# A change to a kernel

A Trainium2 kernel in Tile. Each change is traced through the code before it is run; then its result is given, and at the end why.

## The inputs

From the reference program:

~~~python
D_MODEL = 1024
BATCH = 1
SEQ = 512
DEPTH = 2
N_MIXERS = 4
D_FF = 2816
EPS = 1e-6
S5_GROUP = 16
S5_GROUPS = D_MODEL // S5_GROUP
S5_STATE = 64
DT_MIN = 1e-3
DT_MAX = 1e-1
CONV_W = 31
GM_CHUNK = 128
GM_E = 2 * D_MODEL
GM_HEADS = 8
HEAD_DIM = 64
AT_HEADS = D_MODEL // HEAD_DIM
PATTERNS = ((128, 1), (512, 4), (2048, 16))
N_PATTERNS = len(PATTERNS)
BLOCK = 128
NUM_BUCKETS = 32
MAX_DISTANCE = 2048
kernel_name = "hybrid_interleaved_s5_conv_gmlp_dilated_attn"
~~~

The reference program's inputs, by name, type and shape:

~~~text
x: float32 [1, 512, 1024]
norm_pre: float32 [2, 3, 1024]
norm_post: float32 [2, 3, 1024]
ffn_w1: float32 [2, 2, 1024, 2816]
ffn_w3: float32 [2, 2, 1024, 2816]
ffn_w2: float32 [2, 2, 2816, 1024]
rel_bias: float32 [32, 48]
s5_w_in: float32 [1, 1024, 1024]
s5_a_re: float32 [1, 64, 64]
s5_a_im: float32 [1, 64, 64]
s5_log_dt: float32 [1, 64]
s5_b_re: float32 [1, 64, 64, 16]
s5_b_im: float32 [1, 64, 64, 16]
s5_c_re: float32 [1, 64, 16, 64]
s5_c_im: float32 [1, 64, 16, 64]
s5_d: float32 [1, 1024]
s5_w_glu: float32 [1, 1024, 1024]
s5_b_glu: float32 [1, 1024]
s5_w_out: float32 [1, 1024, 1024]
cv_w_in: float32 [1, 1024, 2048]
cv_b_in: float32 [1, 2048]
cv_dw: float32 [1, 31, 1024]
cv_dw_b: float32 [1, 1024]
cv_ln_g: float32 [1, 1024]
cv_ln_b: float32 [1, 1024]
cv_w_out: float32 [1, 1024, 1024]
cv_b_out: float32 [1, 1024]
gm_w_in: float32 [0, 1024, 4096]
gm_b_in: float32 [0, 4096]
gm_ln_g: float32 [0, 2048]
gm_ln_b: float32 [0, 2048]
gm_w_s: float32 [0, 8, 128, 128]
gm_b_s: float32 [0, 8, 128]
gm_w_out: float32 [0, 2048, 1024]
gm_b_out: float32 [0, 1024]
at_w_qkv: float32 [0, 1024, 9216]
at_w_out: float32 [0, 1024, 1024]
~~~

## The kernel

This version passes the check below. Parts that the changes do not touch are left out, as marked.

~~~python
from contextlib import ExitStack
import concourse.bass as bass
import concourse.tile as tile
from concourse import mybir
from concourse._compat import with_exitstack
F32 = mybir.dt.float32
F32R = mybir.dt.float32r
AF = mybir.ActivationFunctionType
ALU = mybir.AluOpType
P = 128
T = 512
NK = 8
NF = 22
EPS_SUM = 1024e-6
V_PRE, V_POST, V_BGLU, V_CBIN, V_DWB, V_LNG, V_LNB, V_CBOUT, V_DW = 0, 48, 96, 104, 120, 128, 136, 144, 152
CONV_W = 31
ND = 9
C_METHOD = "DGDGTTTX"
X_TAPS = 20
BUD_D = (5, 9, 9, 9, 18, 18)
BUD_G = (7, 7, 7, 7, 12, 12)
@with_exitstack
def trunk(ctx: ExitStack, tc: tile.TileContext, h, plan):
    nc = tc.nc
    PE, ACT, DVE, POOL = nc.tensor, nc.scalar, nc.vector, nc.gpsimd
    ctx.enter_context(tc.manual_schedule())
    cpool = ctx.enter_context(tc.tile_pool(name="cpool", bufs=1))
    pages = ctx.enter_context(tc.tile_pool(name="pages", bufs=39))
    rawp = ctx.enter_context(tc.tile_pool(name="rawp", bufs=3))
    statp = ctx.enter_context(tc.tile_pool(name="statp", bufs=2))
    tmpp = ctx.enter_context(tc.tile_pool(name="tmpp", bufs=5))
    psp = ctx.enter_context(tc.tile_pool(name="psp", bufs=8, space=bass.MemoryType.PSUM))
    count = [0]
    def nm(s):
        count[0] += 1
        return f"{s}{count[0]}"
    def page(dt=F32R):
        return pages.tile([P, 2, T], dt, tag="pg", name=nm("pg"))
    def flat(v):
        return v.rearrange("p a b -> p (a b)")
    def tmp():
        return tmpp.tile([P, T], F32, tag="tmp", name=nm("tmp"))
    def psum():
        return psp.tile([P, T], F32, tag="ps", name=nm("ps"))
    x = cpool.tile([P, NK, T], F32, name="x")
    vec = cpool.tile([P, h["vec"].shape[1]], F32, name="vec")
    gsc = cpool.tile([P, 96], F32, name="gsc")
    ones = cpool.tile([P, P], F32, name="ones")
    eps = cpool.tile([P, 1], F32, name="eps")
    lng = cpool.tile([P, 8], F32, name="lng")
    units = [h[name][i] for name, i in plan["units"]]
    NU = len(units)
    raws, halves = {}, {}
    ptr = {"dma": 0, "split": 0}
    lo_engine = [DVE]
    def w_dma(n):
        while ptr["dma"] <= min(n, NU - 1):
            r = rawp.tile([P, 1024], F32, tag="raw", name=nm("raw"))
            nc.sync.dma_start(out=r, in_=units[ptr["dma"]])
            raws[ptr["dma"]] = r
            ptr["dma"] += 1
    def want(n):
        while ptr["split"] <= min(n, NU - 1):
            u = ptr["split"]
            w_dma(u)
            r = raws.pop(u)
            hi, lo = page(), page()
            hv, lv = hi.rearrange("p a b -> p (a b)"), lo.rearrange("p a b -> p (a b)")
            ACT.copy(hv, r)
            lo_engine[0].tensor_tensor(lv, r, hv.bitcast(F32), op=ALU.subtract)
            halves[u] = tuple(v.rearrange("p (k m) -> p k m", m=P) for v in (hv, lv))
            ptr["split"] += 1
            w_dma(u + 3)
    def mm3(out, u, s, xh, xl, start, stop):
        hi, lo = halves[u]
        PE.matmul(out, lhsT=hi[:, s, :], rhs=xh, start=start, stop=False)
        PE.matmul(out, lhsT=hi[:, s, :], rhs=xl, start=False, stop=False)
        PE.matmul(out, lhsT=lo[:, s, :], rhs=xh, start=False, stop=stop)
    def stat(acc):
        ps = psum()
        PE.matmul(ps[:, : acc.shape[1]], lhsT=ones, rhs=acc, start=True, stop=True)
        return ps[:, : acc.shape[1]]
    def rsqrt_steps(ps, y):
        n = y.shape[1]
        y0, u = tmp()[:, :n], tmp()[:, :n]
        ACT.activation(y0, ps, AF.Abs_reciprocal_sqrt, bias=eps)
        return [
            lambda: DVE.scalar_tensor_tensor(u, y0, -0.5, y0, op0=ALU.mult, op1=ALU.mult),
            lambda: DVE.scalar_tensor_tensor(u, ps, EPS_SUM, u, op0=ALU.add, op1=ALU.mult),
            lambda: DVE.scalar_tensor_tensor(y, u, 1.5, y0, op0=ALU.add, op1=ALU.mult),
        ]
    def rsqrt(ps, y):
        for f in rsqrt_steps(ps, y):
            f()
    def stat_tile():
        return statp.tile([P, T], F32, tag="acc", name=nm("acc"))
    def y_tile():
        return statp.tile([P, T], F32, tag="y", name=nm("y"))
    bg = {q: [] for q in "DEKTQP"}
    def pump(q, n=1):
        while n and bg[q]:
            if next(bg[q][0], StopIteration) is StopIteration:
                bg[q].pop(0)
            else:
                n -= 1
    def flush():
        while any(bg.values()):
            for q in "DEQKTP":
                pump(q)
    FULL = slice(0, T)
    HALVES = (slice(0, T // 2), slice(T // 2, T))
    def split_hi(k, cs, xn, pre, acc2):
        ACT.activation(xn[k][:, 0, cs], x[:, k, cs], AF.Copy, scale=gsc[:, pre + k : pre + k + 1])
        if k == 0:
            ACT.activation(acc2[:, cs], x[:, k, cs], AF.Square)
        else:
            sq = tmp()
            ACT.activation(sq[:, cs], x[:, k, cs], AF.Square)
            POOL.tensor_tensor(acc2[:, cs], acc2[:, cs], sq[:, cs], op=ALU.add)
    def split_lo(k, cs, xn, pre):
        g = gsc[:, pre + k : pre + k + 1]
        DVE.scalar_tensor_tensor(
            xn[k][:, 1, cs], x[:, k, cs], g, xn[k][:, 0, cs].bitcast(F32), op0=ALU.mult, op1=ALU.subtract
        )
    def entry_step(k, cs, xn, u0, ps4, outs=range(4)):
        for j in outs:
            mm3(ps4[j][:, cs], u0 + j, k, xn[k][:, 0, cs], xn[k][:, 1, cs], k == 0, k == NK - 1)
    def start(pre):
        xn = [page() for _ in range(NK)]
        acc2 = stat_tile()
        ps4 = [psum() for _ in range(4)]
        want(1)
        for k in range(NK):
# ... lines 134 to 142 left out
    def entry_norm(e):
        ps = stat(e["acc2"])
        e["y"] = y_tile()
        rsqrt(ps, e["y"])
    def proj(u0, nk, rhs, post, nl, pre, xn, bias=None, lead=None):
        acc, acc2 = stat_tile(), stat_tile()
        hp = [page(F32) for _ in range(4)]
        hs = [hp[m // 2][:, m % 2, :] for m in range(NK)]
        un = u0 + nk
        def unit(m, k):
            return u0 + (m * nk + k) // 8, (m * nk + k) % 8
        def product(m, k, ps, cs):
            u, s = unit(m, k)
            mm3(ps, u, s, rhs[k][:, 0, cs], rhs[k][:, 1, cs], k == 0, k == nk - 1)
        def evac(m, ps, cs):
            b = 0.0 if bias is None else bias[:, m : m + 1]
            if m == 0:
                ACT.activation(acc[:, cs], ps, AF.Square, bias=b)
            else:
                sq = tmp()
                ACT.activation(sq[:, cs], ps, AF.Square, bias=b)
                DVE.tensor_tensor(acc[:, cs], acc[:, cs], sq[:, cs], op=ALU.add)
        def copy(m, ps, cs):
            if bias is None:
                DVE.tensor_copy(hs[m][:, cs], ps)
            else:
                DVE.tensor_scalar(hs[m][:, cs], ps, bias[:, m : m + 1], None, op0=ALU.add)
        if lead is not None:
            want(unit(3, nk - 1)[0])
            ps4 = [psum() for _ in range(4)]
            for s in range(2 * nk + 2):
                ck = lead(s)
                if ck:
                    for m in range(4):
                        product(m, ck[1], ps4[m][:, ck[0]], ck[0])
            want(unit(4, nk - 1)[0])
            for m in range(4):
                evac(m, ps4[m], FULL)
                copy(m, ps4[m], FULL)
        pend = None
        for m in range(0 if lead is None else 4, NK - nl):
            ps = psum()
            for k in range(nk):
                if k == 0 or unit(m, k)[1] == 0:
                    want(min(unit(m, k)[0] + 2, un - 1))
                product(m, k, ps, FULL)
                if k == 1 and pend:
                    evac(*pend)
                    copy(*pend)
# ... lines 192 to 197 left out
        want(un - 1)
        if pre is not None:
            want(un + 2)
        ACT.preload_act_table(AF.Abs_reciprocal_sqrt)
        last = range(NK - nl, NK)
        A, B = HALVES
        n = T // 2
        y = y_tile()
        for m in last:
            ps = psum()[:, :n]
            for k in range(nk):
                product(m, k, ps, A)
            evac(m, ps, A)
            copy(m, ps, A)
        psb = {}
        for i, (m, k) in enumerate((m, k) for m in last for k in range(nk)):
            if i == 8:
                sa = stat(acc[:, A])
                if pre is not None:
                    want(un + 3)
                rsqrt(sa, y[:, A])
            if k == 0:
                psb[m] = psum()[:, :n]
            product(m, k, psb[m], B)
            if k == nk - 1 and m != NK - 1:
                evac(m, psb[m], B)
                copy(m, psb[m], B)
        pb = psb[NK - 1]
        todo = [(cs, k) for cs in HALVES for k in range(NK)]
        ps4 = [psum() for _ in range(4)] if pre is not None else None
        ts = {}
        def scaled(cs, k):
            ts[cs.start, k] = t = tmp()
            DVE.tensor_tensor(t[:, cs], hs[k][:, cs], y[:, cs], op=ALU.mult)
        def added(cs, k):
            t = ts.pop((cs.start, k))
            DVE.scalar_tensor_tensor(
                x[:, k, cs], t[:, cs], gsc[:, post + k : post + k + 1], x[:, k, cs], op0=ALU.mult, op1=ALU.add
            )
            if pre is not None:
                split_hi(k, cs, xn, pre, acc2)
            else:
                (nc.sync, nc.scalar)[k % 2].dma_start(out=h["out"][:, k, cs], in_=x[:, k, cs])
        side = []
        for s in range(len(todo) + 2):
            if s < len(todo):
                scaled(*todo[s])
            if side:
                side.pop(0)()
            if 1 <= s <= len(todo):
                added(*todo[s - 1])
            if s >= 2 and pre is not None:
                cs, k = todo[s - 2]
                split_lo(k, cs, xn, pre)
# ... lines 252 to 255 left out
            if s == 4:
                sb = stat(acc[:, B])
                side = rsqrt_steps(sb, y[:, B])
        return {"xn": xn, "ps": ps4, "acc2": acc2, "u": un} if pre is not None else None
    def ffn(e, post, pre, new_xn=None):
        u0, xn = e["u"], e["xn"]
        g = []
        def evac(m, pa, pb):
            y = e["y"]
            a, b = tmp(), tmp()
            DVE.tensor_tensor(a, pa, y, op=ALU.mult)
            ACT.activation(a, a, AF.Silu)
            DVE.tensor_tensor(b, pb, y, op=ALU.mult)
            DVE.tensor_tensor(a, a, b, op=ALU.mult)
            t = page()
            ACT.copy(t[:, 0, :], a)
            DVE.tensor_tensor(t[:, 1, :], a, t[:, 0, :].bitcast(F32), op=ALU.subtract)
            g.append(t)
        pend = None
        for m in range(2, NF):
            pump("Q")
            pa, pb = psum(), psum()
            for j, ps in enumerate((pa, pb)):
                want(u0 + 2 * m + j)
                for k in range(NK):
                    mm3(ps, u0 + 2 * m + j, k, xn[k][:, 0, :], xn[k][:, 1, :], k == 0, k == NK - 1)
                    if m == 2 and j == 0 and k == 4:
                        entry_norm(e)
                    if j == 1 and k == 3:
                        pump("K")
            if m == 2:
# ... lines 287 to 296 left out
            pump("Q", 1 + m % 2)
            lo_engine[0] = POOL if bg["D"] and not bg["E"] else DVE
        evac(*pend)
        return proj(u0 + 2 * NF, NF, g, post, 1, pre, g[:NK])
    if any(k == "s5" for k, _ in plan["subs"]):
        drp = ctx.enter_context(tc.tile_pool(name="drp", bufs=1, space=bass.MemoryType.DRAM))
        tab_d = drp.tile([8, P, 3584], F32, name="tab_d")
        f_d = drp.tile([256, P], F32, name="f_d")
        u_d = drp.tile([8, P, T], F32, name="u_d")
        y_d = drp.tile([8, P, T], F32, name="y_d")
        m4 = cpool.tile([P, 32], F32, name="m4")
    def s5_params(tb, F):
        scr = [page(F32).rearrange("p a (b n) -> p (a b) n", n=32) for _ in range(2)]
        ident = tmp()[:, :P]
        prm = tmp()[:, :96]
        nc.sync.dma_start(out=prm, in_=h["s5p"])
        nc.sync.dma_start(out=ident, in_=h["ident"])
        ar, ai, ldt = (prm[:, 32 * i : 32 * i + 32] for i in range(3))
        free = [s[:, j, :] for s in scr for j in range(32)]
        def new():
            return free.pop()
        def tt(a, b, op, o=None):
            o = new() if o is None else o
            DVE.tensor_tensor(o, a, b, op=op)
            return o
        def ts(a, c, op, c2=None, op2=None, o=None):
            o = new() if o is None else o
            if op2 is None:
                DVE.tensor_scalar(o, a, c, None, op0=op)
            else:
                DVE.tensor_scalar(o, a, c, c2, op0=op, op1=op2)
            return o
        def stt(a, c, b, op, op2, o=None):
            o = new() if o is None else o
            DVE.scalar_tensor_tensor(o, a, c, b, op0=op, op1=op2)
            return o
        M, A, S = ALU.mult, ALU.add, ALU.subtract
        MAGIC = 12582912.0
        def rnd(v):
            ts(v, MAGIC, A, o=v)
            return ts(v, MAGIC, S, o=v)
        def give(*vs):
            free.extend(vs)
        def exp(v, o):
            c = ts(v, -104.0, ALU.max, 89.0, ALU.min)
# ... lines 342 to 392 left out
        def cmul(a, b, o):
            t1, t2 = tt(a[0], b[0], M), tt(a[1], b[1], M)
            t3, t4 = tt(a[0], b[1], M), tt(a[1], b[0], M)
            tt(t1, t2, S, o=o[0])
            tt(t3, t4, A, o=o[1])
            give(t1, t2, t3, t4)
            return o
# ... lines 400 to 403 left out
        tt(dt, ai, M, o=v)
        cs, sn = new(), new()
# ... lines 406 to 421 left out
        tt(mag, cs, M, o=a1[0])
        tt(mag, sn, M, o=a1[1])
# ... lines 424 to 428 left out
        tt(mag, mag, M, o=mag)
        tt(mag, mag, M, o=m4)
# ... lines 431 to 433 left out
        tt(den, t2, A, o=den)
        DVE.reciprocal(den, den)
        f = (new(), new())
        tt(nr, ar, M, o=f[0])
        tt(a1[1], ai, M, o=t2)
        tt(f[0], t2, A, o=f[0])
        tt(a1[1], ar, M, o=f[1])
        tt(nr, ai, M, o=t2)
        tt(f[1], t2, S, o=f[1])
        tt(f[0], den, M, o=f[0])
        tt(f[1], den, M, o=f[1])
# ... lines 445 to 452 left out
        yield
        ft = tmp()[:, :256].rearrange("p (a c) -> p a c", a=2)
        for a in range(2):
            ps = psum()
            PE.transpose(ps[:, :P], F[:, a * P : a * P + P], ident)
            DVE.tensor_copy(ft[:, a, :], ps[:, :P])
        nc.sync.dma_start(out=f_d.rearrange("(a r) c -> r a c", a=2), in_=ft)
        yield
    def s5_turn(tb):
        H = page(F32).rearrange("p r (q c) -> p r q c", c=16)
# ... lines 463 to 473 left out
        for i in range(8):
            E = page(F32).rearrange("p r (q c) -> p r q c", q=4)
# ... lines 476 to 488 left out
    def s5_in():
        M, A, S = ALU.mult, ALU.add, ALU.subtract
        def load(i):
            bt, fb = page(F32), page(F32)
            nc.sync.dma_start(out=flat(bt), in_=h["s5b"][i, :, :1024])
            for t in range(4):
                src = f_d[t * 64 + i * 8 : t * 64 + i * 8 + 8, :].rearrange("r c -> (r c)")
                nc.sync.dma_start(out=flat(fb)[32 * t : 32 * t + 32, :], in_=src.partition_broadcast(32))
            return bt, fb
# ... lines 498 to 510 left out
    def s5_ops(tb, F):
        M, A, S = ALU.mult, ALU.add, ALU.subtract
        Fv = F.rearrange("p (t i r q) -> p t i r q", t=4, i=8, r=2)
        quads = lambda z: z.rearrange("p (q k g) -> p q k g", q=4, k=4)
        def load(i):
            cb = page(F32)
            nc.sync.dma_start(out=flat(cb)[:, :640], in_=h["s5b"][i, :, 1024:])
            return flat(cb)[:, :640].rearrange("p (n q g) -> p n q g", n=5, q=4)
        def kernels(i, v, qm, bx, ps):
            for q in range(4):
                for r in range(2):
                    PE.matmul(
                        ps[:, q * P : q * P + P],
                        lhsT=bx[:, r, q * P : q * P + P],
                        rhs=qm[:, r, q].rearrange("p k g -> p (k g)"),
                        start=r == 0,
                        stop=r == 1,
                    )
            bg["T"].append(toeplitz(i, v, bx, ps))
            yield
        def toeplitz(i, v, bx, ps):
            mm = bx[:, 0, :]
            DVE.memset(mm, 0.0)
            mv, pv = quads(mm), quads(ps)
            for t in range(4):
                s = slice(32 * t, 32 * t + 32)
                DVE.tensor_copy(mv[s, :, t:4, :], pv[s, :, 0 : 4 - t, :])
                DVE.tensor_tensor(mv[s, :, t, :], mv[s, :, t, :], v[s, 4], op=A)
            nc.sync.dma_start(out=tab_d[i, :, 3072:3584], in_=mm)
            yield
        nxt = load(0)
        for i in range(8):
            v, nxt = nxt, load(i + 1) if i < 7 else None
            qm, wk = page(F32).rearrange("p r (q k g) -> p r q k g", q=4, k=4), flat(page(F32))
            w, w2 = wk[:, :T], tmp()
            q4 = wk[:, T : T + 256].rearrange("p (r q g) -> p r q g", r=2, q=4)
            bb = wk[:, T + 256 :].rearrange("p (r q g) -> p r q g", r=2, q=4)
            pows = {n: tb[n][:, 4 * i : 4 * i + 4, :] for n in ("ar", "ai", "nar", "nai")}
            for r, (n0, n1) in enumerate((("ar", "nai"), ("nai", "nar"))):
                for o, ks in ((qm[:, r], slice(0, 4)), (q4[:, r].unsqueeze(2), slice(4, 5))):
                    nk = ks.stop - ks.start
                    t = (w, w2)[r][:, : 128 * nk].rearrange("p (q k g) -> p q k g", q=4, k=nk)
                    c0, c1 = (v[:, j].unsqueeze(2).to_broadcast([P, 4, nk, 32]) for j in (0, 1))
                    w0, w1 = (pows[n][:, :, ks].unsqueeze(3).to_broadcast([P, 4, nk, 32]) for n in (n0, n1))
                    eng = (DVE, POOL)[r]
                    eng.tensor_tensor(o, c0, w0, op=M)
# ... lines 557 to 574 left out
            for r in range(2):
                ACT.copy(quads(bx[:, r]), bb[:, r].unsqueeze(2).to_broadcast([P, 4, 4, 32]))
            bg["K"].append(kernels(i, v, qm, bx, psum()))
            yield
    def s5_prep():
        def params():
            p0, p1 = (flat(page(F32)) for _ in range(2))
            F, tb = p0[:, 640:896], {}
            for j, n in enumerate(("ar", "ai", "nar", "nai")):
                tb[n] = p0[:, 160 * j : 160 * j + 160].rearrange("p (q k) -> p q k", k=5)
            for j, n in enumerate(("er", "ei")):
                tb[n] = p1[:, 224 * j : 224 * j + 224].rearrange("p (j q) -> p j q", j=7)
            tb["turn"] = lambda: bg["E"].append(s5_turn(tb))
            yield from s5_params(tb, F)
            bg["Q"].append(s5_ops(tb, F))
            bg["P"].append(s5_in())
        bg["D"].append(params())
    def s5(e, post, pre):
        u0, xn = e["u"], e["xn"]
        M, A, D = ALU.mult, ALU.add, ALU.subtract
        tabs, wk, st, yf, yhl = {}, {}, {}, {}, {}
        yfp = [None] * 4
        quad = lambda v: v.rearrange("p (q c) -> p q c", q=4)
        def load(i, parts):
            if i > 7:
                return
            for a in parts:
                v = page(F32)
                n = 512 if a == 3 else 1024
                nc.sync.dma_start(out=flat(v)[:, :n], in_=tab_d[i, :, 1024 * a : 1024 * a + n])
                tabs.setdefault(i, {})[a] = v.rearrange("p r (q s) -> p r q s", q=4)
        def stack(i):
            if i > 7:
                return
            u, mu = tmp(), tabs[i][3]
            DVE.tensor_tensor(u, banks.pop(i), e["y"], op=M)
            nc.sync.dma_start(out=u_d[i], in_=u)
            src = u_d[i].rearrange("(q f) (t c) -> t f q c", q=4, t=4)
            for t in range(4):
                nc.sync.dma_start(out=mu[32 * t : 32 * t + 32, 1], in_=src[t])
        def inputs(i):
            p, mu = tabs[i][0], tabs[i][3]
            wk[i] = [quad(psum()) for _ in range(2)]
            for r, b in enumerate(wk[i]):
                for j in range(4):
                    PE.matmul(b[:, j, :], lhsT=p[:, r, j, :], rhs=mu[:, 1, j, :], start=True, stop=True)
        def turn(i):
            b0, b1 = wk[i]
            c, s = tabs[i][2][:, 0], tabs[i][2][:, 1]
            X, Y = (page(F32).rearrange("p r (q c) -> p r q c", q=4) for _ in range(2))
# ... lines 625 to 629 left out
            POOL.tensor_tensor(X[:, 1], X[:, 1], Y[:, 1], op=D)
            cf = tmp()
            POOL.memset(quad(cf)[:, :, 0:1], 0.0)
            ACT.copy(quad(cf)[:, :, 1:], m4[:, 4 * i : 4 * i + 4].unsqueeze(2).to_broadcast([P, 4, P - 1]))
            wk[i] = X, Y, cf
        def scan(i):
# ... lines 636 to 642 left out
            S = page(F32).rearrange("p r (q c) -> p r q c", q=4)
# ... lines 644 to 647 left out
        def back(i):
            X, Y, cf = wk.pop(i)
            S = st[i]
            n = P - 1
            c, s = (tabs[i][2][:, r, :, :n] for r in range(2))
            DVE.tensor_tensor(S[:, 1, :, 1:], Y[:, 0, :, :n], s, op=M)
            POOL.tensor_tensor(S[:, 1, :, 1:], S[:, 1, :, 1:], Y[:, 1, :, :n], op=A)
            DVE.tensor_tensor(X[:, 0, :, :n], Y[:, 0, :, :n], c, op=M)
            DVE.tensor_tensor(S[:, 0, :, 1:], X[:, 0, :, :n], X[:, 1, :, :n], op=D)
        def outputs(i):
            p, q, E, mu = (tabs[i][a] for a in range(4))
            del tabs[i]
            S = st.pop(i)
            ps = psum()
            for j in range(4):
                o = ps[:, j * P : j * P + P]
                PE.matmul(o, lhsT=mu[:, 0, j, :], rhs=mu[:, 1, j, :], start=True, stop=False)
                PE.matmul(o, lhsT=q[:, 0, j, :], rhs=S[:, 0, j, :], start=False, stop=False)
                PE.matmul(o, lhsT=q[:, 1, j, :], rhs=S[:, 1, j, :], start=False, stop=True)
            ys = tmp()
            ACT.activation(ys, ps, AF.Gelu_apprx_tanh)
            dst = y_d[i].rearrange("(q f) (t c) -> t f q c", q=4, t=4)
# ... lines 670 to 675 left out
        def parts(i):
            if i < 0:
                return
            t = page()
            ACT.copy(t[:, 0, :], yf[i])
            DVE.tensor_tensor(t[:, 1, :], yf[i], t[:, 0, :].bitcast(F32), op=D)
            yhl[i] = t
        banks = {j: e["ps"][j] for j in range(4)}
        def win(j, norm=False):
            want(u0 + j + 1)
            banks[j] = psum()
            for k in range(NK):
                mm3(banks[j], u0 + j, k, xn[k][:, 0, :], xn[k][:, 1, :], k == 0, k == NK - 1)
                if norm and k == 4:
                    entry_norm(e)
        g0 = u0 + 8
        g4 = []
        def glu_step(k):
            if k < 0:
                return
            if k == 0:
                g4.extend(psum() for _ in range(4))
            for j in range(4):
                mm3(g4[j], g0 + j, k, yhl[k][:, 0, :], yhl[k][:, 1, :], k == 0, k == NK - 1)
# ... lines 700 to 722 left out
            load(i, (1,))
            load(i + 3, (3,))
            stack(i + 3)
            back(i - 1)
            scan(i)
            if i == 2:
                want(g0 + 3)
            glu_step(i - 3)
            outputs(i - 1)
        parts(5)
        back(7)
        glu_step(5)
        outputs(7)
        parts(6)
        glu_step(6)
        parts(7)
        glu_step(7)
        ACT.preload_act_table(AF.Sigmoid)
        z = []
        def gate(j, ps):
            sg = tmp()
            ACT.activation(sg, ps, AF.Sigmoid, bias=vec[:, V_BGLU + j : V_BGLU + j + 1])
            DVE.tensor_tensor(sg, sg, yf[j], op=M)
            t = page()
            ACT.copy(t[:, 0, :], sg)
            DVE.tensor_tensor(t[:, 1, :], sg, t[:, 0, :].bitcast(F32), op=D)
            z.append(t)
        want(g0 + 4)
        for j in range(4):
            gate(j, g4[j])
        for j in range(4, 8):
            want(g0 + j + 1)
            ps = psum()
            for k in range(NK):
                mm3(ps, g0 + j, k, yhl[k][:, 0, :], yhl[k][:, 1, :], k == 0, k == NK - 1)
            gate(j, ps)
        return proj(u0 + 16, NK, z, post, 2, pre, [page() for _ in range(NK)])
    if any(k == "conv" for k, _ in plan["subs"]):
        drc = ctx.enter_context(tc.tile_pool(name="drc", bufs=1, space=bass.MemoryType.DRAM))
        z_d = drc.tile([8, P, T], F32, name="z_d")
        c_d = drc.tile([8, P, T], F32, name="c_d")
    def conv(e, post, pre):
        u0, xn = e["u"], e["xn"]
        M, A, S = ALU.mult, ALU.add, ALU.subtract
        nat = lambda v: v.rearrange("p (c t) -> p t c", t=4)
        per = lambda v: v.rearrange("p (t c) -> p t c", t=4)
        quad = lambda v: v.rearrange("p (q c) -> p q c", q=4)
        cp = [page(F32) for _ in range(4)]
        cs = [cp[i // 2][:, i % 2, :] for i in range(NK)]
        sums, kp = page(F32), page(F32)
        s1, s2, nk = sums[:, 0, :], sums[:, 1, :], kp[:, 0, :]
        zs, ops = {}, {}
        queue = {"D": [], "G": []}
        fin = []
        def dw(i, w):
            return vec[:, V_DW + 31 * i + w : V_DW + 31 * i + w + 1]
        def gate(i, pa, pb):
            y = e["y"]
            a, b = tmp(), tmp()
            DVE.tensor_tensor(b, pb, y, op=M)
            ACT.activation(b, b, AF.Sigmoid, bias=vec[:, V_CBIN + 8 + i : V_CBIN + 9 + i])
            DVE.tensor_tensor(a, pa, y, op=M)
            bi = vec[:, V_CBIN + i : V_CBIN + i + 1]
            if C_METHOD[i] == "T":
                DVE.scalar_tensor_tensor(a, a, bi, b, op0=A, op1=M)
                nc.sync.dma_start(out=z_d[i], in_=a)
                z = pages.tile([P, 4, P + 8], F32, tag="pg", name=nm("pg"))
                POOL.memset(z[:, :, 0:8], 0.0)
                src = z_d[i].rearrange("(q f) (t c) -> t f q c", q=4, t=4)
                for t in range(4):
                    nc.sync.dma_start(out=z[32 * t : 32 * t + 32, :, 8:], in_=src[t])
                zs[i] = z
                return
            z = flat(page(F32))
            POOL.memset(z[:, 0:32], 0.0)
            DVE.scalar_tensor_tensor(nat(z[:, 32:544]), per(a), bi, per(b), op0=A, op1=M)
            n = {"D": CONV_W, "G": 0, "X": X_TAPS}[C_METHOD[i]]
            fp = flat(page(F32)) if n else None
            f = [fp[:, :T], fp[:, T:]] if n else None
            if n:
                queue["D"].append(taps_dve(i, z, n, f))
            if n < CONV_W:
                queue["G"].append(taps_pool(i, z, n, f))
        def total(i, a, b, eng):
            eng.tensor_tensor(per(cs[i]), nat(a), nat(b), op=A)
            fin.append(lambda: shifted(i))
        def taps_dve(i, z, n, acc):
            last = n < CONV_W
            for w in range(n):
                v = z[:, 2 + w : 2 + w + T]
                a = acc[w % 2]
                if w == 0 and last:
                    DVE.scalar_tensor_tensor(nat(a), nat(v), dw(i, w), per(nk), op0=M, op1=A)
                elif w == 0:
                    DVE.tensor_scalar(a, v, dw(i, w), None, op0=M)
                elif w == 1:
                    DVE.tensor_scalar(a, v, dw(i, w), vec[:, V_DWB + i : V_DWB + i + 1], op0=M, op1=A)
                else:
                    DVE.scalar_tensor_tensor(a, v, dw(i, w), a, op0=M, op1=A)
                yield
            if last:
                DVE.tensor_tensor(acc[0], acc[0], acc[1], op=A)
            else:
                total(i, acc[0], acc[1], DVE)
            yield
        def taps_pool(i, z, n, part):
            gp, hp = flat(page(F32)), flat(page(F32))
            acc, free = gp[:, :T], [gp[:, T:], hp[:, :T], hp[:, T:]]
            for w in range(n, CONV_W):
                v = z[:, 2 + w : 2 + w + T]
                if w == n:
                    b = vec[:, V_DWB + i : V_DWB + i + 1] if n == 0 else 0.0
                    ACT.activation(acc, v, AF.Identity, scale=dw(i, w), bias=b)
                else:
                    a = free[w % 3]
                    ACT.activation(a, v, AF.Copy, scale=dw(i, w))
                    if w < CONV_W - 1 or n:
                        POOL.tensor_tensor(acc, acc, a, op=A)
                    else:
                        total(i, acc, a, POOL)
                yield
            if n:
                fin.append(lambda: total(i, acc, part[0], DVE))
        def shifted(i):
            if i == 0:
                ps = psum()
                PE.matmul(ps, lhsT=ones, rhs=cs[0], start=True, stop=True)
                ACT.activation(nk, ps, AF.Copy, scale=-1.0 / P)
                fin.append(lambda: sums_of(0))
            else:
                sums_of(i)
        seen = []
        def sums_of(i):
            if C_METHOD[i] == "T":
                DVE.scalar_tensor_tensor(cs[i], cs[i], vec[:, V_DWB + i : V_DWB + i + 1], nk, op0=A, op1=A)
            elif C_METHOD[i] != "X":
                DVE.tensor_tensor(cs[i], cs[i], nk, op=A)
            if not seen:
                ACT.activation(s2, cs[i], AF.Square)
            else:
                sq = tmp()
                ACT.activation(sq, cs[i], AF.Square)
                DVE.tensor_tensor(s1, cs[seen[0]] if len(seen) == 1 else s1, cs[i], op=A)
                DVE.tensor_tensor(s2, s2, sq, op=A)
            seen.append(i)
        def operators(i):
            t = C_METHOD[:i].count("T")
            op = []
            for a in range(5):
                v = flat(page(F32))
                n = min(1024, 4 * ND * P - 1024 * a)
                nc.sync.dma_start(out=v[:, :n], in_=h["toep"][t, :, 1024 * a : 1024 * a + n])
                op += [v[:, P * d : P * d + P] for d in range(n // P)]
            ops[i] = op
        def banded(i):
            z, op = zs.pop(i), ops.pop(i)
            ps = psum()
            for q in range(4):
                for d in range(ND):
                    PE.matmul(
                        ps[:, q * P : q * P + P],
                        lhsT=op[ND * q + d],
                        rhs=z[:, q, 8 - d : 8 - d + P],
                        start=d == 0,
                        stop=d == ND - 1,
                    )
            c = tmp()
            ACT.copy(c, ps)
            dst = c_d[i].rearrange("(q f) (t c) -> t f q c", q=4, t=4)
            for t in range(4):
                nc.sync.dma_start(out=dst[t], in_=quad(c[32 * t : 32 * t + 32, :]))
            nc.sync.dma_start(out=cs[i], in_=c_d[i])
            fin.append(lambda: shifted(i))
        def step(kind, n):
            while n and queue[kind]:
                if next(queue[kind][0], StopIteration) is StopIteration:
                    queue[kind].pop(0)
                else:
                    n -= 1
        def finish():
            now, fin[:] = list(fin), []
            for f in now:
                f()
        tt = [i for i in range(NK) if C_METHOD[i] == "T"]
        pend = None
        want(u0 + 7)
        for i in range(2, NK):
            want(u0 + 2 * i + 1)
            pa, pb = psum(), psum()
            for j, ps in enumerate((pa, pb)):
                for k in range(NK):
                    mm3(ps, u0 + 2 * i + j, k, xn[k][:, 0, :], xn[k][:, 1, :], k == 0, k == NK - 1)
                    if i == 2 and j == 0 and k == 4:
                        entry_norm(e)
            want(u0 + 2 * i + 3)
            if i == 2:
                ACT.preload_act_table(AF.Sigmoid)
                for n in range(2):
                    gate(n, e["ps"][2 * n], e["ps"][2 * n + 1])
            else:
                gate(*pend)
            pend = i, pa, pb
            if i in tt:
                operators(i)
            finish()
            step("D", BUD_D[i - 2])
            step("G", BUD_G[i - 2])
            if i - 2 in tt:
                banded(i - 2)
        gate(*pend)
        want(u0 + 16 + 3)
        for i in (6, 7):
            if i in tt:
                banded(i)
        while queue["D"] or queue["G"]:
            step("D", 2)
            step("G", 1)
        while fin:
            finish()
        ACT.preload_act_table(AF.Abs_reciprocal_sqrt)
        p1, p2 = stat(s1), stat(s2)
        q, v, y0, w = tmp(), tmp(), tmp(), tmp()
        yp = page(F32)
        y, my = yp[:, 0, :], yp[:, 1, :]
        for cs_ in HALVES:
            ACT.activation(q[:, cs_], p1[:, cs_], AF.Square, scale=1.0 / 32)
            DVE.tensor_tensor(v[:, cs_], p2[:, cs_], q[:, cs_], op=S)
            ACT.activation(y0[:, cs_], v[:, cs_], AF.Abs_reciprocal_sqrt, bias=eps)
        ACT.preload_act_table(AF.Silu)
        def newton(c):
            return [
                lambda: DVE.scalar_tensor_tensor(w[:, c], y0[:, c], -0.5, y0[:, c], op0=M, op1=M),
                lambda: DVE.scalar_tensor_tensor(w[:, c], v[:, c], EPS_SUM, w[:, c], op0=A, op1=M),
                lambda: DVE.scalar_tensor_tensor(y[:, c], w[:, c], 1.5, y0[:, c], op0=A, op1=M),
                lambda: DVE.scalar_tensor_tensor(my[:, c], p1[:, c], 1.0 / 1024, y[:, c], op0=M, op1=M),
            ]
        for f in newton(HALVES[0]):
            f()
        side = newton(HALVES[1])
        rhs = [page() for _ in range(NK)]
        todo = [(c, k) for c in HALVES for k in range(NK)]
        def lead(s):
            if s < len(todo):
                c, k = todo[s]
                DVE.tensor_tensor(cs[k][:, c], cs[k][:, c], y[:, c], op=M)
                if side:
                    side.pop(0)()
                DVE.tensor_tensor(cs[k][:, c], cs[k][:, c], my[:, c], op=S)
                ACT.activation(
                    cs[k][:, c], cs[k][:, c], AF.Silu, scale=lng[:, k : k + 1], bias=vec[:, V_LNB + k : V_LNB + k + 1]
                )
                ACT.copy(rhs[k][:, 0, c], cs[k][:, c])
            if s >= 2:
                c, k = todo[s - 2]
                DVE.tensor_tensor(rhs[k][:, 1, c], cs[k][:, c], rhs[k][:, 0, c].bitcast(F32), op=S)
                return c, k
        return proj(
            u0 + 16, NK, rhs, post, 2, pre, [page() for _ in range(NK)], bias=vec[:, V_CBOUT : V_CBOUT + 8], lead=lead
        )
    nc.scalar.dma_start(out=vec, in_=h["vec"])
    for k in range(NK):
        nc.sync.dma_start(out=x[:, k, :], in_=h["x"][:, k, :])
        if k == 0:
            w_dma(1)
    w_dma(2)
    DVE.memset(ones, 1.0)
    DVE.memset(eps, EPS_SUM)
    for i, (lay, sub) in enumerate([(a, b) for a in range(2) for b in range(3)]):
        DVE.tensor_scalar(gsc[:, i * 8 : i * 8 + 8], vec[:, V_PRE + i * 8 : V_PRE + i * 8 + 8], 32.0, None, op0=ALU.mult)
        f = 32.0 if sub == 1 else 16.0
# ... lines 993 to 1002 left out
    for i, (kind, idx) in enumerate(subs):
        pre = subs[i + 1][1] * 8 if i + 1 < len(subs) else None
        post = 48 + idx * 8
        if kind == "ffn":
            e = ffn(e, post, pre)
        elif kind == "s5":
            e = s5(e, post, pre)
        else:
            e = conv(e, post, pre)
def lay_out(inputs, subs):
# ... lines 1013 to 1015 left out
    def cols(v):
        return v.reshape(-1, P).T
    def square(w):
        return np.ascontiguousarray(w.reshape(-1, P, w.shape[1] // P, P).transpose(2, 1, 0, 3)).reshape(-1, P, 1024)
    for kind, idx in subs:
        i, s = divmod(idx, 3)
        if kind == "ffn":
            j = s // 2
            w13 = np.stack([square(a["ffn_w1"][i, j]), square(a["ffn_w3"][i, j])], 1).reshape(44, P, 1024)
            w2 = a["ffn_w2"][i, j].reshape(NF, P, NK, P).transpose(2, 0, 1, 3).reshape(22, 8, P, P)
            h[f"w13_{idx}"] = w13
            h[f"w2_{idx}"] = np.ascontiguousarray(w2.transpose(0, 2, 1, 3)).reshape(22, P, 1024)
            units += [(f"w13_{idx}", n) for n in range(44)] + [(f"w2_{idx}", n) for n in range(22)]
        elif kind == "s5":
            for n in ("w_in", "w_glu", "w_out"):
                h["s5_" + n] = square(a["s5_" + n][0])
                units += [("s5_" + n, m) for m in range(8)]
            two = lambda v: v[0].reshape(32, 2, 64).transpose(1, 2, 0).reshape(P, 32)
            dt = np.broadcast_to(a["s5_log_dt"][:, :, None], (1, 64, 64))
            h["s5p"] = np.concatenate([two(a["s5_a_re"]), two(a["s5_a_im"]), two(dt)], 1)
            nat = np.zeros((5, 2, 64, 32, 2, 16), np.float32)
            bt = np.zeros((2, 4, 2, 16, 32, 2, 64), np.float32)
            dd = a["s5_d"][0].reshape(32, 2, 16)
            d = np.zeros((4, 2, 16, 32, 2, 16), np.float32)
            for r, n in enumerate(("re", "im")):
                b = a["s5_b_" + n][0].reshape(32, 2, 64, 16)
                c = a["s5_c_" + n][0].reshape(32, 2, 16, 64)
                for g in range(2):
                    nat[r, g, :, :, g, :] = c[:, g].transpose(2, 0, 1)
                    nat[2 + r, g, :, :, g, :] = b[:, g].transpose(1, 0, 2)
                    bt[r, :, g, :, :, g, :] = b[:, g].transpose(2, 0, 1)[None]
            for g in range(2):
                for k in range(16):
                    d[:, g, k, :, g, k] = dd[:, g, k][None]
            nat = nat.reshape(5, P, 8, 128)
            nat[4] = d.reshape(P, 8, 128)
            bt = bt.reshape(2, P, 8, 512)
            h["s5b"] = np.concatenate(
                [bt.transpose(2, 1, 0, 3).reshape(8, P, 1024), nat.transpose(2, 1, 0, 3).reshape(8, P, 640)], 2
            )
            h["ident"] = np.eye(P, dtype=np.float32)
        else:
            w = square(a["cv_w_in"][0]).reshape(2, 8, P, 1024)
            h["cv_w_in"] = np.ascontiguousarray(w.transpose(1, 0, 2, 3)).reshape(16, P, 1024)
            h["cv_w_out"] = square(a["cv_w_out"][0])
            units += [("cv_w_in", m) for m in range(16)] + [("cv_w_out", m) for m in range(8)]
            toep = np.zeros((NK, 4, 32, 4, ND, 4, 32), np.float32)
            taps = a["cv_dw"][0].reshape(CONV_W, NK, 4, 32)
            f = np.arange(32)
            for dl in range(ND):
                for t in range(4):
                    for t2 in range(4):
                        w = 30 - (4 * dl + t2 - t)
                        if 0 <= w < CONV_W:
                            toep[:, t, f, :, dl, t2, f] = taps[w].transpose(2, 0, 1)
            toep = toep.reshape(NK, P, 4 * ND * P)
            h["toep"] = toep[[i for i in range(NK) if C_METHOD[i] == "T"]]
    parts = [cols(a["norm_pre"].reshape(-1)), cols(a["norm_post"].reshape(-1))]
    parts += [cols(a[n][0]) for n in ("s5_b_glu", "cv_b_in", "cv_dw_b", "cv_ln_g", "cv_ln_b", "cv_b_out")]
    parts.append(a["cv_dw"][0].reshape(CONV_W, NK, P).transpose(2, 1, 0).reshape(P, NK * CONV_W))
    h["vec"] = np.ascontiguousarray(np.concatenate(parts, 1))
    xt = a["x"][0].reshape(T // 4, 4, NK, P).transpose(3, 2, 1, 0)
    h["x"] = np.ascontiguousarray(xt).reshape(P, NK, T)
    return h, {"units": units, "subs": subs}
SUBS = [("ffn", 0), ("s5", 1), ("ffn", 2), ("ffn", 3), ("conv", 4), ("ffn", 5)]
def kernel(**inputs):
    import numpy as np
    import concourse.bacc as bacc
    from concourse.bass_utils import run_bass_kernel_spmd
    arrays, plan = lay_out(inputs, SUBS)
    nc = bacc.Bacc("TRN2", target_bir_lowering=False, num_devices=1)
    h = {n: nc.dram_tensor(n, v.shape, mybir.dt.from_np(v.dtype), kind="ExternalInput").ap() for n, v in arrays.items()}
    h["out"] = nc.dram_tensor("out", (P, NK, T), F32, kind="ExternalOutput").ap()
    with tile.TileContext(nc) as tc:
        trunk(tc, h, plan)
    r = run_bass_kernel_spmd(nc, [arrays], core_ids=[0])
    o = r.results[0]["out"].reshape(P, NK, 4, T // 4).transpose(3, 2, 1, 0)
    return np.ascontiguousarray(o).reshape(1, T, 1024)
~~~

## The check

Each version is built for the chip and then run in the instruction-level simulator with its race detector on. The run must end, and the outputs must be finite and agree with the reference within bounds. A version can fail by a data race, a semaphore race, a deadlock, NaN or inf, wrong values, a read of memory that it has not written, or a refusal by the build. The simulator fills memory that was never written with NaN and refuses most reads of bytes that still belong to an earlier tile. Tile gives a tile its slot at its first write; tiles of one tag take their slots in the order in which the code first writes them, while other ready work may be reordered; a deadlock over slots is found when the kernel is built.

## Change 1, to the kernel above

~~~diff
--- before.py
+++ after.py
@@ -15,10 +15,9 @@
 V_PRE, V_POST, V_BGLU, V_CBIN, V_DWB, V_LNG, V_LNB, V_CBOUT, V_DW = 0, 48, 96, 104, 120, 128, 136, 144, 152
 CONV_W = 31
 ND = 9
-C_METHOD = "DGDGTTTX"
-X_TAPS = 20
-BUD_D = (5, 9, 9, 9, 18, 18)
-BUD_G = (7, 7, 7, 7, 12, 12)
+C_TAPS = (31, 0, 16, None, None, None, None, 20)
+BUD_D = (6, 9, 9, 16, 16, 16)
+BUD_G = (7, 7, 7, 13, 13, 13)
 @with_exitstack
 def trunk(ctx: ExitStack, tc: tile.TileContext, h, plan):
     nc = tc.nc
@@ -769,8 +768,7 @@
         quad = lambda v: v.rearrange("p (q c) -> p q c", q=4)
         cp = [page(F32) for _ in range(4)]
         cs = [cp[i // 2][:, i % 2, :] for i in range(NK)]
-        sums, kp = page(F32), page(F32)
-        s1, s2, nk = sums[:, 0, :], sums[:, 1, :], kp[:, 0, :]
+        nk = stat_tile()
         zs, ops = {}, {}
         queue = {"D": [], "G": []}
         fin = []
@@ -783,7 +781,7 @@
             ACT.activation(b, b, AF.Sigmoid, bias=vec[:, V_CBIN + 8 + i : V_CBIN + 9 + i])
             DVE.tensor_tensor(a, pa, y, op=M)
             bi = vec[:, V_CBIN + i : V_CBIN + i + 1]
-            if C_METHOD[i] == "T":
+            if C_TAPS[i] is None:
                 DVE.scalar_tensor_tensor(a, a, bi, b, op0=A, op1=M)
                 nc.sync.dma_start(out=z_d[i], in_=a)
                 z = pages.tile([P, 4, P + 8], F32, tag="pg", name=nm("pg"))
@@ -796,7 +794,7 @@
             z = flat(page(F32))
             POOL.memset(z[:, 0:32], 0.0)
             DVE.scalar_tensor_tensor(nat(z[:, 32:544]), per(a), bi, per(b), op0=A, op1=M)
-            n = {"D": CONV_W, "G": 0, "X": X_TAPS}[C_METHOD[i]]
+            n = C_TAPS[i]
             fp = flat(page(F32)) if n else None
             f = [fp[:, :T], fp[:, T:]] if n else None
             if n:
@@ -807,11 +805,10 @@
             eng.tensor_tensor(per(cs[i]), nat(a), nat(b), op=A)
             fin.append(lambda: shifted(i))
         def taps_dve(i, z, n, acc):
-            last = n < CONV_W
             for w in range(n):
                 v = z[:, 2 + w : 2 + w + T]
                 a = acc[w % 2]
-                if w == 0 and last:
+                if w == 0 and i == NK - 1:
                     DVE.scalar_tensor_tensor(nat(a), nat(v), dw(i, w), per(nk), op0=M, op1=A)
                 elif w == 0:
                     DVE.tensor_scalar(a, v, dw(i, w), None, op0=M)
@@ -820,7 +817,7 @@
                 else:
                     DVE.scalar_tensor_tensor(a, v, dw(i, w), a, op0=M, op1=A)
                 yield
-            if last:
+            if n < CONV_W:
                 DVE.tensor_tensor(acc[0], acc[0], acc[1], op=A)
             else:
                 total(i, acc[0], acc[1], DVE)
@@ -848,25 +845,32 @@
                 ps = psum()
                 PE.matmul(ps, lhsT=ones, rhs=cs[0], start=True, stop=True)
                 ACT.activation(nk, ps, AF.Copy, scale=-1.0 / P)
-                fin.append(lambda: sums_of(0))
-            else:
-                sums_of(i)
+                have.append(0)
+            fin.append(lambda: sums_of(i)) if i == 0 or not have else sums_of(i)
+        have = []
         seen = []
         def sums_of(i):
-            if C_METHOD[i] == "T":
+            if not have:
+                fin.append(lambda: sums_of(i))
+                return
+            if C_TAPS[i] is None:
                 DVE.scalar_tensor_tensor(cs[i], cs[i], vec[:, V_DWB + i : V_DWB + i + 1], nk, op0=A, op1=A)
-            elif C_METHOD[i] != "X":
+            elif i < NK - 1:
                 DVE.tensor_tensor(cs[i], cs[i], nk, op=A)
-            if not seen:
-                ACT.activation(s2, cs[i], AF.Square)
-            else:
-                sq = tmp()
-                ACT.activation(sq, cs[i], AF.Square)
-                DVE.tensor_tensor(s1, cs[seen[0]] if len(seen) == 1 else s1, cs[i], op=A)
-                DVE.tensor_tensor(s2, s2, sq, op=A)
-            seen.append(i)
+            sq = tmp()
+            ACT.activation(sq, cs[i], AF.Square)
+            seen.append((cs[i], sq))
+        def add_sums():
+            if not ps12:
+                ps12.extend((psum(), psum()))
+            while seen:
+                first, last = not added, len(added) == NK - 1
+                for ps, v in zip(ps12, seen.pop(0)):
+                    PE.matmul(ps, lhsT=ones, rhs=v, start=first, stop=last)
+                added.append(0)
+        ps12, added = [], []
         def operators(i):
-            t = C_METHOD[:i].count("T")
+            t = C_TAPS[:i].count(None)
             op = []
             for a in range(5):
                 v = flat(page(F32))
@@ -903,9 +907,10 @@
             now, fin[:] = list(fin), []
             for f in now:
                 f()
-        tt = [i for i in range(NK) if C_METHOD[i] == "T"]
+        banks = [i for i in range(NK) if C_TAPS[i] is None]
         pend = None
         want(u0 + 7)
+        operators(banks[0])
         for i in range(2, NK):
             want(u0 + 2 * i + 1)
             pa, pb = psum(), psum()
@@ -922,25 +927,26 @@
             else:
                 gate(*pend)
             pend = i, pa, pb
-            if i in tt:
-                operators(i)
             finish()
             step("D", BUD_D[i - 2])
             step("G", BUD_G[i - 2])
-            if i - 2 in tt:
-                banded(i - 2)
+            if i - 1 in banks:
+                banded(i - 1)
+                if i < NK - 1:
+                    operators(i)
         gate(*pend)
         want(u0 + 16 + 3)
-        for i in (6, 7):
-            if i in tt:
-                banded(i)
         while queue["D"] or queue["G"]:
             step("D", 2)
             step("G", 1)
+            if len(added) < 5:
+                finish()
+                add_sums()
         while fin:
             finish()
+            add_sums()
         ACT.preload_act_table(AF.Abs_reciprocal_sqrt)
-        p1, p2 = stat(s1), stat(s2)
+        p1, p2 = ps12
         q, v, y0, w = tmp(), tmp(), tmp(), tmp()
         yp = page(F32)
         y, my = yp[:, 0, :], yp[:, 1, :]
@@ -1069,7 +1075,7 @@
                         if 0 <= w < CONV_W:
                             toep[:, t, f, :, dl, t2, f] = taps[w].transpose(2, 0, 1)
             toep = toep.reshape(NK, P, 4 * ND * P)
-            h["toep"] = toep[[i for i in range(NK) if C_METHOD[i] == "T"]]
+            h["toep"] = toep[[i for i in range(NK) if C_TAPS[i] is None]]
     parts = [cols(a["norm_pre"].reshape(-1)), cols(a["norm_post"].reshape(-1))]
     parts += [cols(a[n][0]) for n in ("s5_b_glu", "cv_b_in", "cv_dw_b", "cv_ln_g", "cv_ln_b", "cv_b_out")]
     parts.append(a["cv_dw"][0].reshape(CONV_W, NK, P).transpose(2, 1, 0).reshape(P, NK * CONV_W))
~~~

### Trace

**Step 1. Inventory, in diff order.**
- Constants: `C_TAPS = (31, 0, 16, None, None, None, None, 20)`, new budgets. Block 2 becomes mixed, block 3 banded.
- `nk` moves from tag "pg" to `stat_tile()`, tag "acc", 2 slots; `sums` is dropped.
- `gate`: dispatch by `C_TAPS[i]`.
- `taps_dve`: the `nk` seed only for i = 7; the acc merge for every n < 31.
- `shifted`/`sums_of`: deferral through `have`; each block leaves `(cs[i], sq)` in `seen`, sq of tag "tmp" (5 slots).
- `add_sums`: accumulates in `ps12`, two tag "ps" tiles (8 slots).
- `operators`/`banded`: the first bank is loaded before the loop; banded(i-1) then operators(i).
- Tail: `finish()`/`add_sums()`, `p1, p2 = ps12`.
- `lay_out`: `toep` gets four blocks.

**Step 2. Budgets by hand.** `taps_dve(0)` yields 32 times and block 2 yields 17. D totals are 6, 15, 24, 40, so block 0 ends at i=5 with 8 steps of block 2 done; i=6 has 16 for the 9 left. G: block 1 needs 31, with totals 7, 14, 21, 34, so it ends at i=5 with 3 of block 2's 15 yields. At i=6, 12 more, and the thirteenth `next` runs `fin.append(lambda: total(i, acc, part[0], DVE))`. Could that total read `part[0]` before the merge? `step("D", ...)` precedes `step("G", ...)` at i=6 and finishes the merge; the total is emitted at i=7. Closed.

**Step 3. Bias and shift, once each.** Block 2: DVE w=1 adds `V_DWB`; the pool side starts with `b = 0.0` as n is 16; `sums_of` adds `nk` because 2 < NK - 1. Block 7: `nk` enters at w=0, the bias at w=1, and `sums_of` adds neither. Blocks 3-6 take both in the `scalar_tensor_tensor`. Blocks 0 and 1 take the bias in their taps and `nk` in `sums_of`. Each block has one of each.

**Step 4. Is `nk` written before its reads?**
- i=4: banded(3) appends shifted(3).
- i=5: `have` is empty, so sums_of(3) is appended. Then shifted(0), shifted(1) and shifted(4) are added.
- i=6: sums_of(3) re-appends itself. shifted(0) does the matmul, writes `nk`, sets `have`, and defers sums_of(0). shifted(1) and shifted(4) run sums_of at once, after the write in code.
- i=7: sums_of(3), sums_of(0), total(2), and shifted(5) → sums_of(5).

Block 7's taps start after the loop. Every reader follows the writer, and Tile tracks the dependency.

**Step 5. Tag "acc".** The entry's `acc2` is last read by `entry_norm` at i=2, and `nk` is first written at i=6. `proj` then first writes `acc` in `evac`, after the last `nk` reader. The sequence entry `acc2`, `nk`, `acc`, next `acc2` fits two slots, since a slot is bound at first write.

**Step 6. Tag "tmp": do the waiting sq tiles lock five slots?** They are freed only by the matmuls of `add_sums`, which is first called after the loop. i=6: sq1, sq4. banded(5) takes c, and gate(6) takes a, b: at most five live. i=7 finish: sq3, sq0, sq5. Five are now held. Next comes `c = tmp()` in banded(6), then a, b of gate(7), then sq2, sq6, all ahead of `add_sums` in the code.

So `ACT.copy(c, ps)` must wait for `PE.matmul(..., rhs=sq1)`, written later in the code on another engine. Does that matmul depend on c? On PE the instructions after banded(6)'s products are the `add_sums` matmuls themselves; `want(u0 + 16 + 3)`, gate(7) and the tap steps have none. The first five pairs are blocks 1, 4, 3, 0, 5; their cs and sq are all emitted before c. Their PSUM tiles: open then are pa, pb of i=7 and banded(6)'s ps, three of eight, so `ps12` gets slots without c. "ps" first writes keep code order.

The graph is acyclic: sq1 matmul → c, sq4 → a, sq3 → b, sq0 → sq2, sq5 → sq6. The last two pairs then follow. Ready PE work may pass the blocked ACT copy. The residual risk is a scheduler that would not look past it.

**Step 7. Tag "pg", 39 slots.** Two pages fewer for sums/kp. Around i=5: xn 8, cp 3, weight halves 8, block 0 2, block 1 3, block 2 4, z4 1, operators 5: 34. operators(5) waits for banded(4), emitted just before it, so its slots come free. Before the loop the extra five meet 8 xn, at most 16 halves and 4 leftover hp: 33. z of `[P, 4, P + 8]` is 544 words, within the 1024-word slot.

**Step 8. Bank indices.** `C_TAPS[:i].count(None)` gives 0, 1, 2, 3 for blocks 3-6, and `toep` holds those four in that order. operators(3) precedes banded(3) at i=4; gate(3), the pend of i=3, is emitted earlier in that same trip, so `zs[3]` exists. Likewise (4, i=5), (5, i=6), (6, i=7). operators(7) is excluded by `i < NK - 1`.

**Step 9. Accumulation flags.** After the loop `fin` holds shifted(2), shifted(6). The first tail trip leaves seven entries; `first` is true only for the first, and `last` is false for all seven. `len(added) < 5` is then false. The D side of block 7 needs 21 yields at two per trip and the G side 11, both done before `while fin`. Then total(7); next shifted(7) → sums_of(7), and `add_sums` runs with len 7, `last` true. Eight entries are complete before `p1, p2` are read. The Trainium skill's PSUM page says a first-flagged matmul clears the whole bank's bits on the quadrants it writes; each group of `ps12` owns its bank, since `psum()` fills 512 fp32, so no foreign group is disturbed.

**Step 10. Operand rules and overwrites.** fp32 `ones` with fp32 cs/sq matches the old `stat`. `v` reads only p2 from PSUM, and `my` only p1. Old s1/s2 have no remaining reader in the printed lines. `lead` overwrites cs[k] after the sum matmuls, a tracked WAR. Block 7's `cs` is read after total(7).

**Step 11. Weighing.** Partly omitted `proj` and `start` decide nothing altered here. No wrong order, missing term or uninitialized read was found. The riskiest access is `ACT.copy(c, ps)` in banded(6), with all five tmp slots held; it is closed by `PE.matmul(ps, lhsT=ones, rhs=v, start=first, stop=last)`, whose first five pairs need nothing from c. A slot deadlock at build is the main alternative. The forecast is a pass.

Verdict before the run: it passes the check (chance of passing: 69 in 100).

### Result

The version passed the check.

## Why change 1 passed

A near version read memory that it had not written, or went out of bounds:

~~~text
RuntimeError: Attempt to read data for sbuf tensor acc1549_10668 (id: 1325) accessed memory that's potentially conflicting with
  - acc1406_9533 (line 95, id: 1197)
~~~

From that version to this one:

~~~diff
--- before.py
+++ after.py
@@ -846,9 +846,12 @@
                 PE.matmul(ps, lhsT=ones, rhs=cs[0], start=True, stop=True)
                 ACT.activation(nk, ps, AF.Copy, scale=-1.0 / P)
-                fin.append(lambda: sums_of(0))
-            else:
-                sums_of(i)
+                have.append(0)
+            fin.append(lambda: sums_of(i)) if i == 0 or not have else sums_of(i)
+        have = []
         seen = []
         def sums_of(i):
+            if not have:
+                fin.append(lambda: sums_of(i))
+                return
             if C_TAPS[i] is None:
                 DVE.scalar_tensor_tensor(cs[i], cs[i], vec[:, V_DWB + i : V_DWB + i + 1], nk, op0=A, op1=A)
~~~

The easiest place to break is the first read of `nk`. Block 3 is now banded: `banded(3)` at i=4 queues `shifted(3)`, which runs at i=5. Block 0 needs 32 yields and the D budgets total 6, 15, 24, 40, so `shifted(0)` is queued only at i=5 and writes `nk` at i=6.

The version holds because `have` is empty until that write is in the code. `shifted(3)` then queues `sums_of(3)`, which queues itself again at i=6 and reads `nk` at i=7.

The near version lacked both tests and ran `sums_of(3)` at i=5. Its `scalar_tensor_tensor` read `nk`, a `stat_tile()` of tag "acc", before any write. The message reports a read of `acc1549_10668` over bytes of `acc1406_9533`. The likely pair is `nk` and an "acc" tile of the preceding `proj`; the message gives no role for either.

The deciding rule comes from the check's text: a slot is taken at first write, and most reads of bytes that still belong to an earlier tile are refused.

In the kernel before the change, the first banded block was 4, run at i=6 and shifted at i=7. Block 0's 32 yields ended at i=5 (5, 14, 23, 32), so `nk` was written at i=6, one trip earlier.

On a chip. No chip run of this version is shown, and a pass in the simulator leaves that open.

The trace in hindsight. The forecast was right. Step 4 decided it: its trip-by-trip order of `shifted(3)`, `shifted(0)` and `sums_of(3)` recounts correctly.

Step 6 has one false detail: "sq4 → a, sq3 → b". In `gate`, `b` is written first by `DVE.tensor_tensor(b, pb, y, op=M)`, so in release order b follows sq4 and a follows sq3. Its conclusion stands, since neither matmul needs a or b.

The other recounts agree: 17 and 15 yields for block 2, 34 and 33 pages, seven pairs and then the eighth.

The pass settles step 6's doubt about a slot deadlock at build. Step 5's reuse of tag "acc" relies partly on `proj`, some of whose lines are left out; no printed line contradicts it.

To carry over. When a change moves a block earlier in a queue of deferred steps, run the budgets trip by trip and check that the shared tile's first write is emitted before every consumer. Where it is not, look for an explicit deferral such as `have`.
